# A change to a kernel

A Trainium2 kernel in Tile for eight cores. Each change is traced through the code before it is run; then its result is given, and at the end why.

## The inputs

From the reference program:

~~~python
D_MODEL = 1024
BATCH = 1
SEQ = 512
DEPTH = 1
HEAD_DIM = 64
RWKV_HEADS = 8
ATTN_HEADS = 8
RWKV_WIDTH = RWKV_HEADS * HEAD_DIM
ATTN_WIDTH = ATTN_HEADS * HEAD_DIM
D_MIX = RWKV_WIDTH + ATTN_WIDTH
DECAY_RANK = 64
ICLR_RANK = 64
MOBA_BLOCK = 256
MOBA_TOPK = 3
Q_CHUNK = 32
RMS_EPS = 1e-6
GN_EPS = 64e-5
NEG = -1e30
N_RWKV_COLS = 3 * RWKV_WIDTH + DECAY_RANK + ICLR_RANK
N_ATTN_COLS = 3 * ATTN_WIDTH
D_IN_PROJ = N_RWKV_COLS + N_ATTN_COLS + D_MIX
RWKV_SPLITS = (RWKV_WIDTH, 2 * RWKV_WIDTH, 3 * RWKV_WIDTH, 3 * RWKV_WIDTH + DECAY_RANK)
kernel_name = "hymba_rwkv7_moba_alibi_sandwich"
_drawn_inputs = setup_float32
def setup_float32(seed: int = 0) -> dict:
    key = jax.random.key(0)
    ks = jax.random.split(key, 16)
    L, D = DEPTH, D_MODEL
    nrm = jax.random.normal
    return {
        "x": nrm(ks[0], (BATCH, SEQ, D), jnp.float32),
        "g_pre": 1.0 + 0.05 * nrm(ks[1], (L, D), jnp.float32),
        "w_in": nrm(ks[2], (L, D, D_IN_PROJ), jnp.float32) * D ** -0.5,
        "tshift_mu": jax.random.uniform(ks[3], (L, N_RWKV_COLS), jnp.float32),
        "w0": jax.random.uniform(ks[4], (L, RWKV_WIDTH), jnp.float32, -6.0, 1.0),
        "w2": nrm(ks[5], (L, DECAY_RANK, RWKV_WIDTH), jnp.float32) * 0.5 * DECAY_RANK ** -0.5,
        "a0": 0.1 * nrm(ks[6], (L, RWKV_WIDTH), jnp.float32),
        "a2": nrm(ks[7], (L, ICLR_RANK, RWKV_WIDTH), jnp.float32) * 0.5 * ICLR_RANK ** -0.5,
        "k_k": 0.85 + 0.05 * nrm(ks[8], (L, RWKV_WIDTH), jnp.float32),
        "k_a": 1.0 + 0.05 * nrm(ks[9], (L, RWKV_WIDTH), jnp.float32),
        "r_k": 0.1 * nrm(ks[10], (L, RWKV_HEADS, HEAD_DIM), jnp.float32),
        "lnx_w": 1.0 + 0.05 * nrm(ks[11], (L, RWKV_WIDTH), jnp.float32),
        "lnx_b": 0.02 * nrm(ks[12], (L, RWKV_WIDTH), jnp.float32),
        "w_out": nrm(ks[13], (L, D_MIX, D), jnp.float32) * D_MIX ** -0.5,
        "g_post": 1.0 + 0.05 * nrm(ks[14], (L, D), jnp.float32),
    }
def setup_float32(seed=0):
    import zlib
    import numpy as np
    out = dict(_drawn_inputs(seed))
    spreads = {}
    factors = {'w2': 3.408, 'lnx_b': 4.393}
    for name, (base, spread) in spreads.items():
        noise = np.random.default_rng([zlib.crc32(name.encode()), seed]).standard_normal(out[name].shape)
        drawn = base * np.exp(spread * noise) if base else spread * noise
        out[name] = __import__('jax').numpy.asarray(drawn.astype(out[name].dtype))
    for name, factor in factors.items():
        out[name] = (out[name] * factor).astype(out[name].dtype)
    return out
def setup_inputs():
    return {k: jnp.asarray(v).astype(jnp.bfloat16) for k, v in setup_float32(0).items()}
~~~

## The kernel

This version passes the check below. Parts that the changes do not touch are left out, as marked.

~~~python
import numpy as np
import ml_dtypes
import concourse.bass as bass
from concourse import mybir
AX = ("core_a", "core_b", "hbm")
BF = mybir.dt.bfloat16
FH = mybir.dt.bfloat16
F32 = mybir.dt.float32
ACTF = mybir.ActivationFunctionType
ALU = mybir.AluOpType
T, D, HD, C = 512, 1024, 64, 64
DEC = float(np.exp(-0.5) / 2.0)
NEG = -1e30
RMS_EPS, GN_EPS = 1e-6, 64e-5
GROUPS = [list(range(8))]
# ... lines 16 to 27 left out
def _consts():
# ... lines 29 to 38 left out
    c["mD"] = up.T & same8
    c["mM"] = up.T & same64 & ~same8
    c["mS"] = up & same64
    c["mI"] = (p[:, None] <= p[None]) & same64
    c["neg"] = np.where(p[None] > p[:, None], NEG, 0.0)
    c["negT"] = np.where(p[:, None] > p[None], NEG, 0.0)
    c["II"] = np.vstack([np.eye(64)] * 2)
    tri = np.zeros((128, 2, 65))
    for b in range(2):
        tri[64 * b:64 * b + 64, b, 1:] = np.triu(np.ones((64, 64)))
    c["tri"] = tri.reshape(128, 130)
    c["mh"] = np.repeat((p[:, None] // 64 == np.arange(2)[None]).astype(float), 64, axis=1)
    names, offs, o = [], {}, 0
    for k, v in c.items():
        offs[k] = (o, v.shape[1])
        o += v.shape[1]
    return np.concatenate([np.asarray(v, dtype=np.float64) for v in c.values()], axis=1).astype(ml_dtypes.bfloat16), offs
def kernel(tc, ins, outs):
    nc = tc.nc
    x, win_d, wout_d, out = ins["x"], ins["w_in"], ins["w_out"], outs[0]
    carr, coff = _consts()
    cdram = nc.inline_tensor(carr, name="cst")
    s_ = np.arange(512)
    al = np.stack([np.stack([np.where(s_ >= 256, 256.0, 0.0), s_ % 256]) * 2.0 ** -(h + 1) for h in range(8)])
    idd = nc.inline_tensor(np.eye(128).astype(ml_dtypes.bfloat16), name="idd")
    alib = nc.inline_tensor(al.reshape(16, 512).astype(ml_dtypes.bfloat16), name="alib")
    rmp = nc.inline_tensor(np.tile(np.arange(65) - 64.0, 4)[None].astype(ml_dtypes.bfloat16), name="rmp")
    with nc.allow_low_precision(reason="bf16 factors"), tc.sbuf_pool(name="sb", bufs=1) as sb, tc.psum_pool(name="ps", bufs=1) as pp:
        def S(shape, dt=BF, name=None):
            return sb.tile(shape, dt, name=name)
        xt = [S([128, 1024], BF, f"xt{i}") for i in range(4)]
        id_t = S([128, 128], BF, "id_t")
        g8 = S([8, 128], BF, "g8")
        cst = S([128, carr.shape[1]], BF, "cst_sb")
        def cs(k, p0=0, p1=128):
            if k == "ident":
                return id_t[p0:p1, :]
            o, n = coff[k]
            return cst[p0:p1, o:o + n]
        def wsrc(base):
            return win_d[0, :, bass.ds(pid * 64 + base, 64)].rearrange("(kt p) c -> p kt c", p=128)
        L = nc.sync.dma_start
        for i in range(4):
            L(out=xt[i][:], in_=x[0, 128 * i:128 * i + 128, :])
        wwd = S([128, 8, 128], BF, "wwd")
        L(out=wwd[:], in_=win_d[0, :, 1536:1664].rearrange("(kt p) c -> p kt c", p=128))
        L(out=id_t[:], in_=idd[:, :])
        L(out=g8[:], in_=ins["g_pre"][0, :].rearrange("(k p) -> k p", p=128))
        pid = nc.sync.partition_id()
        mu = ins["tshift_mu"]
        pvA = S([4, 128], BF, "pvA")
        L(out=pvA[3:4, :], in_=mu[0:1, 1536:1664])
        for half in range(2):
            L(out=pvA[0:3, 64 * half:64 * half + 64], in_=mu[0, 0:1536].rearrange("(j c) -> j c", c=512)[:, bass.ds(pid * 64, 64)])
        wk = [S([128, 8, 64], BF, f"wk{g}") for g in range(3)]
        for g, base in enumerate([512, 0, 1024]):
            L(out=wk[g][:], in_=wsrc(base))
        w2a = S([65, 64], BF, "w2a")
        L(out=w2a[0:64, :], in_=ins["w2"][0, :, :])
        L(out=w2a[64:65, :], in_=ins["w0"][0:1, :])
        a2a = S([128, 64], BF, "a2a")
        L(out=a2a[64:128, :], in_=ins["a2"][0, :, :])
        pvB = S([6, 128], BF, "pvB")
        for row, s0 in enumerate([ins["k_k"][0:1, :], ins["a0"][0:1, :], ins["k_a"][0:1, :], ins["r_k"][0, 0:1, :], ins["lnx_w"][0:1, :], ins["lnx_b"][0:1, :]]):
            L(out=pvB[row:row + 1, 0:64], in_=s0)
        ramp = S([1, 260], BF, "ramp")
        L(out=ramp[:], in_=rmp[:, :])
        L(out=cst[:], in_=cdram[:, :])
        kat = S([66, 512], BF, "kat")
        qat = S([66, 512], BF, "qat")
        wq = S([128, 8, 320], BF, "wq")
        for n, base in enumerate([1664, 2176, 2688, 3200, 3712]):
            L(out=wq[:, :, 64 * n:64 * n + 64], in_=wsrc(base))
        L(out=kat[64:66, :], in_=alib[bass.ds(pid * 2, 2), :])
        xr = S([128, 2, 256], BF, "xr")
        gpB = S([128, 256], BF, "gpB")
        for q in range(4):
            qs, qc = slice(32 * q, 32 * q + 32), slice(256 * q, 256 * q + 256)
            L(out=xr[qs], in_=x[0, :, qc].rearrange("(h t) c -> t h c", h=2)[bass.ds(pid * 32, 32)])
            L(out=gpB[qs, :], in_=ins["g_post"][0:1, qc].broadcast_to([32, 256]))
        wo = S([128, 8, 1024], BF, "wo")
        L(out=wo[0:64], in_=wout_d[0, 0:512, :].rearrange("(h p) c -> p h c", p=64))
        L(out=wo[64:128], in_=wout_d[0, 512:1024, :].rearrange("(h p) c -> p h c", p=64))
        mm = nc.tensor.matmul
        act = nc.scalar.activation
        V, G, A_ = nc.vector, nc.gpsimd, nc.scalar
        ET = mybir.EngineType
# ... lines 126 to 132 stand in the diff
        ones = S([1, 64], BF, "ones")
        V.memset(ones[:], 1.0)
        mhalf = S([128, 4], F32, "mhalf")
        V.memset(mhalf[:], -0.5)
        V.memset(qat[64:66, :], 1.0)
        gne = S([128, 1], F32, "gne")
        G.memset(gne[:], GN_EPS)
        rme = S([128, 1], F32, "rme")
        G.memset(rme[:], 4 * RMS_EPS)
        def warm(n, name):
            wp = PS([128, 512], F32, name, "a")
            for _ in range(n):
                mm(wp[:], lhsT=zer[:, 0:128], rhs=zer[:], start=True, stop=True)
        gT = S([128, 8], F32, "gT")
        xT = [S([128, 514], BF, f"xT{kt}") for kt in range(8)]
        for kt in range(8):
            G.memset(xT[kt][:, 0:2], 0.0)
        ssa = [S([128, 1], F32, f"ssa{i}") for i in range(4)]
        ssv = [S([128, 1], F32, f"ssv{i}") for i in range(4)]
        rs = [S([128, 1], F32, f"rs{i}") for i in range(4)]
        sqj = [S([128, 512], BF, f"sqj{i}") for i in range(2)]
        xh = [S([128, 1024], BF, f"xh{i}") for i in range(4)]
        mc = S([128, 4], F32, "mc")
        mc1 = S([128, 4], F32, "mc1")
        pc = S([128, 6], F32, "pc")
        bd1s = S([128, 128], BF, "bd1s")
        pch = S([128, 6], F32, "pch")
        pch1 = S([128, 6], F32, "pch1")
        wdm = [S([128, 256], BF, f"wdm{h}") for h in range(2)]
        thw = [S([65, 256], BF, f"thw{h}") for h in range(2)]
        for h in range(2):
            G.memset(thw[h][64:65, :], 1.0)
        wdt = [S([128, 256], BF, f"wdt{h}") for h in range(2)]
        th = S([128, 4, 64], BF, "th")
        ta = S([128, 256], BF, "ta")
        Ep = S([128, 4, 65], BF, "Ep")
        En = S([128, 4, 65], BF, "En")
        sqk, kkn, bm, kmul, kb, kp, nb, Bt, Kt = (S([128, 256], BF, n) for n in ("sqk", "kkn", "bm", "kmul", "kb", "kp2", "nb", "Bt", "Kt"))
        n2c = S([128, 4], F32, "n2c")
        rin = S([128, 4], BF, "rin")
        Q = S([128, 2, 3, 128], BF, "Q")
        quadf = S([128, 128], F32, "quadf")
        v4 = lambda t: t[:].rearrange("p (a b c) -> p a b c", a=2, b=2)
        e4 = lambda t, o: t[:, :, o:o + 64].rearrange("p (a b) c -> p a b c", a=2)
        qv = Q[:].rearrange("p a q (b c) -> p a q b c", b=2)
        pt, pm = {}, {}
        def sumsq(i):
            act(sqj[0][:], xt[i][:, 0:512], ACTF.Square, scale=1.0 / 32.0, accum_out=ssa[i][:])
            V.scalar_tensor_tensor(sqj[1][:], xt[i][:, 512:1024], 1.0 / 1024.0, xt[i][:, 512:1024], ALU.mult, ALU.mult, accum_out=ssv[i][:])
            V.tensor_scalar(ssv[i][:], ssv[i][:], ssa[i][:], RMS_EPS, ALU.add, ALU.add)
            G.tensor_tensor(rs[i][:], ssv[i][:], mhalf[:, 0:1], ALU.pow)
        def tps(hf, kt):
            return (tp0, tp1)[hf][kt // 4][:, kt % 4]
        def norm(i):
            V.tensor_scalar(xh[i][:], xt[i][:], rs[i][:], None, ALU.mult)
            for kt in range(8):
                nc.tensor.transpose(tps(i // 2, kt)[:, 128 * (i % 2):128 * (i % 2) + 128], xh[i][:, 128 * kt:128 * kt + 128], ident)
        def evac(hf, kts, eng):
            for kt in kts:
                o = xT[kt][:, 2 + 256 * hf:258 + 256 * hf]
                if eng is V:
# ... lines 194 to 200 stand in the diff
                mm(wdp[:], lhsT=wwd[:, kt, :], rhs=xT[kt][:, 1 + 256 * h:258 + 256 * h], start=n == 0, stop=n == 7)
        def wd_mix(h):
            act(wdt[h][:], pt["wd", h][:, 1:257], ACTF.Copy, scale=col(mc1, 3))
            V.scalar_tensor_tensor(wdm[h][:], pt["wd", h][:, 0:256], col(mc, 3), wdt[h][:], ALU.mult, ALU.add)
            act(thw[h][0:64, :], wdm[h][0:64, :], ACTF.Tanh)
        def proj(g, name, ns=range(8)):
            if g not in pt:
                pt[g] = PS([128, 257], F32, name)
            for n in ns:
                for h in range(2):
                    mm(pt[g][H2[h], :], lhsT=wk[g][:, KT[n], :], rhs=xT[KT[n]][:, 1 + 256 * h:258 + 256 * h], start=n == 0, stop=n == 7)
        def mix_a(g, prm, name):
            pm[g] = S([128, 256], BF, name + "t"), S([128, 256], BF, name + "m")
            act(pm[g][0][:], pt[g][:, 1:257], ACTF.Copy, scale=col(mc1, prm))
        def mix_b(g, prm):
            V.scalar_tensor_tensor(pm[g][1][:], pt[g][:, 0:256], col(mc, prm), pm[g][0][:], ALU.mult, ALU.add)
            return pm[g][1]
        DT = [S([128, 2, 128], BF, f"DT{h}") for h in range(2)]
        Dm = [S([128, 2, 128], BF, f"Dm{h}") for h in range(2)]
        Mm = [S([128, 2, 128], BF, f"Mm{h}") for h in range(2)]
        YT = [S([128, 2, 128], BF, f"YT{h}") for h in range(2)]
        BM = [S([128, 2, 256], BF, f"BM{h}") for h in range(2)]
        LakT = [S([128, 2, 128], BF, f"LakT{h}") for h in range(2)]
# ... lines 224 to 235 stand in the diff
            norm(0)
            gT_p = PS([128, 8], BF, "gTp", "a")
            nc.tensor.transpose(gT_p[:], g8[:], cs("ident", 0, 8)[:, 0:8])
            warm(2, "warm1")
            sumsq(2)
            V.tensor_copy(gT[:], gT_p[:])
# ... lines 242 to 257 stand in the diff
                    G.tensor_copy(Q[:, i2, 2, 64 * j:64 * j + 64], cs("II"))
            G.tensor_copy(quadf[:], cs("quad"))
            wd_mm(0)
            wd_mix(0)
            wd_mm(1)
            wd_mix(1)
            pvU_p = PS([128, 6], BF, "pvUp", "a")
            proj(0, "kp")
            mix_a(0, 1, "kp")
            proj(1, "rp")
            mix_a(1, 0, "rp")
            nc.tensor.transpose(pvU_p[:], pvB[:], cs("ident", 0, 6)[:, 0:6])
            V.tensor_copy(pc[:], pvU_p[:])
# ... lines 271 to 283 stand in the diff
            V.tensor_scalar(kkn[:], km[:], col(pc, 0), None, ALU.mult)
            cu = PS([128, 260], F32, "cu")
            for h in range(2):
                mm(cu[H2[h], :], lhsT=ones[:], rhs=ramp[:], start=True, stop=False)
# ... lines 288 to 308 stand in the diff
            V.tensor_tensor(qv[:, :, 0], v4(kkn), e4(Ep, 0), ALU.mult)
            V.tensor_tensor(v4(Bt), v4(nb), e4(En, 1), ALU.mult)
# ... lines 311 to 318 stand in the diff
                    mm(P3[h][:, i2, :], lhsT=Q[H2[h], i2, 0, :], rhs=Bt[H2[h], cc], start=True, stop=True)
                    mm(P1[h][:, i2, :], lhsT=Bt[H2[h], cc], rhs=rq, start=True, stop=True)
            def gram2(h):
                P2.append(PS([128, 2, 256], F32, f"P2{h}"))
                for i2 in range(2):
                    cc = slice(128 * i2, 128 * i2 + 128)
                    rq = Q[H2[h], i2, 0:2, :].rearrange("p a b -> p (a b)")
                    mm(P2[h][:, i2, :], lhsT=Kt[H2[h], cc], rhs=rq, start=True, stop=True)
            gram(0)
            gram(1)
            for h in range(2):
                V.tensor_tensor(Dm[h][:], P3[h][:], mb("mD"), ALU.mult)
                V.tensor_tensor(DT[h][:], P1[h][:, :, 0:128], mb("mDT"), ALU.mult)
# ... lines 332 to 386 stand in the diff
            vcp = [PS([128, 2, 64], F32, f"vcp{h}") for h in range(2)]
            for h in range(2):
# ... lines 389 to 549 stand in the diff
            ysq = S([128, 256], BF, f"ysq{h}")
            yP = S([128, 256], BF, f"yP{h}")
            t1 = S([128, 256], BF, f"t1{h}")
            lnv = S([128, 256], F32, f"lnv{h}")
            rg = S([128, 256], BF, f"rg{h}")
            act(ysq[hp, :], yps[h][hp, :], ACTF.Square, scale=0.125)
            V.tensor_tensor(yP[hp, :], yps[h][hp, :], Pg[hp, :], ALU.mult)
            var = PS([128, 256], F32, f"var{h}", "r")
            mm(var[hp, :], lhsT=cs("bd1", 64 * h, 64 * h + 64)[:, hp], rhs=ysq[hp, :], start=True, stop=True)
            act(lnv[hp, :], var[hp, :], ACTF.Ln, bias=gne[hp, :])
            act(rg[hp, :], lnv[hp, :], ACTF.Exp, scale=-0.5)
            V.tensor_tensor(t1[hp, :], yP[hp, :], rg[hp, :], ALU.mult)
            V.tensor_tensor(ysh[h][0:64, :], t1[hp, :], Qg[hp, :], ALU.add)
        def exchange(h):
            yalls[h] = yall = S([128, 8, 32], BF, f"yall{h}")
            with tc.collective(replica_groups=GROUPS, shared_outs=[yall[:]], sems=1) as cc:
                (rv,) = cc.sems
                inc = cc.remote_dma_broadcast_einops(yall[:], ysh[h][:].rearrange("p (s f) -> p s f", s=8), remote_sem=rv, rearrange="R p S f -> S p R f")
                cc.wait_inc(rv, inc, acquire=[yall[:]])
        def tail(h):
            yall = yalls[h]
            op = PS([128, 256], F32, f"op{h}", "r")
            for j in range(8):
                for q in range(4):
                    mm(op[32 * q:32 * q + 32, :], lhsT=yall[:, j, :], rhs=wo[:, j, 256 * q:256 * q + 256], start=j == 0, stop=j == 7, tile_position=(0, 32 * q))
# ... lines 575 to 581 stand in the diff
            orr = S([128, 1], F32, f"orr{h}")
            act(orr[:], ol[:], ACTF.Exp, scale=-0.5)
            res = S([128, 256], F32, f"res{h}")
            V.scalar_tensor_tensor(res[:], op[:], orr[:], gpB[:], ALU.mult, ALU.mult)
            fin = S([128, 256], BF, f"fin{h}")
            V.tensor_tensor(fin[:], res[:], xr[:, h], ALU.add)
            fall = S([128, 8, 256], BF, f"fall{h}")
            with tc.collective(replica_groups=GROUPS, shared_outs=[fall[:]], sems=1) as cc:
                (rv,) = cc.sems
                inc = cc.remote_dma_broadcast_einops(fall[:], fin[:], remote_sem=rv, repeat="R p f -> S p R f")
                cc.wait_inc(rv, inc, acquire=[fall[:]])
            for q in range(4):
# ... lines 594 to 603 stand in the diff
        tail(1)
~~~

## The check

Each version is built for the chip and then run in the instruction-level simulator with its race detector on. The run must end, and the outputs must be finite and agree with the reference within bounds. A version can fail by a data race, a semaphore race, a deadlock, NaN or inf, wrong values, a read of memory that it has not written, or a refusal by the build. The simulator fills memory that was never written with NaN and refuses most reads of bytes that still belong to an earlier tile. Tile gives a tile its slot at its first write; tiles of one tag take their slots in the order in which the code first writes them, while other ready work may be reordered; a deadlock over slots is found when the kernel is built.

## Change 1, to the kernel above

~~~diff
--- before.py
+++ after.py
@@ -126,7 +126,7 @@
         col = lambda t, i: t[:, i:i + 1]
         H2 = (slice(0, 64), slice(64, 128))
         def PS(shape, dt=F32, name=None, tag="r"):
-            return pp.tile(shape, dt, name=name, tag=tag, bufs={"r": 3, "i": 3, "a": 2}[tag])
+            return pp.tile(shape, dt, name=name, tag=tag, bufs={"r": 6, "a": 2}[tag])
         ident = cs("ident")
         zer = S([128, 512], BF, "zer")
         V.memset(zer[:], 0.0)
@@ -194,7 +194,7 @@
                     V.tensor_scalar(o, tps(hf, kt), col(gT, kt), None, ALU.mult)
                 else:
                     act(o, tps(hf, kt), ACTF.Copy, scale=col(gT, kt))
-        KT = (0, 1, 3, 2, 5, 6, 4, 7)
+        KT = (0, 4, 1, 5, 2, 6, 3, 7)
         def wd_mm(h):
             pt["wd", h] = wdp = PS([128, 257], F32, f"wdp{h}")
             for n, kt in enumerate(KT):
@@ -224,12 +224,133 @@
         MrkT = [S([128, 2, 128], BF, f"MrkT{h}") for h in range(2)]
         rbu = [S([128, 2, 128], BF, f"rbu{h}") for h in range(2)]
         p3u = [S([128, 2, 128], BF, f"p3u{h}") for h in range(2)]
-        p2u = [S([128, 2, 256], BF, f"p2u{h}") for h in range(2)]
+        p2u = [S([128, 2, 128], BF, f"p2u{h}") for h in range(2)]
+        p2v = [S([128, 2, 128], BF, f"p2v{h}") for h in range(2)]
         def mb(k):
             return cs(k).unsqueeze(1).broadcast_to([128, 2, 128])
+        done, todo, post = set(), [], []
+        live = [0]
+        def gap(us):
+            while todo:
+                cost, need, new, fn = todo[0]
+                if cost > us + 0.04 or not need <= done or (new and live[0] >= 2):
+                    return
+                todo.pop(0)
+                live[0] += new
+                us -= cost
+                fn()
+        def flush(dve, act_):
+            left = {"v": dve, "a": act_, "g": 9.0}
+            for it in list(post):
+                eng, cost, need, tag, free, fn = it
+                if cost > left[eng] + 0.04 or not need <= done:
+                    left[eng] = -1.0
+                    continue
+                post.remove(it)
+                left[eng] -= cost
+                fn()
+                live[0] -= free
+                if tag:
+                    done.add(tag)
+        PG = {}
+        def alloc(name, shape, dt=F32):
+            PG[name] = PS(shape, dt, name, "a")
+        vo = S([128, 4, 65], BF, "vo")
+        G.memset(vo[:, :, 64:65], 1.0)
+        nm = S([128, 4], BF, "nm")
+        pT = [S([128, 512], BF, f"pT{j}") for j in range(4)]
+        gt = {g: (S([128, 256], BF, g + "t"), S([128, 256], BF, g + "g")) for g in ("gr", "ga")}
+        gr, ga = gt["gr"][1], gt["ga"][1]
+        Pg, Qg, rk, bonv, ql = (S([128, 256], BF, n) for n in ("Pg", "Qg", "rk", "bonv", "ql"))
+        orc = S([128, 4], F32, "orc")
+        on = S([128, 4, 64], BF, "on")
+        ysh = [S([128, 256], BF, f"ysh{h}") for h in range(2)]
+        E = frozenset
+        def T(cost, fn, need=(), new=0):
+            todo.append((cost, E(need), new, fn))
+        def P(eng, cost, fn, need=(), tag=None, free=0):
+            post.append((eng, cost, E(need), tag, free, fn))
+        def q_mm(kt):
+            if kt == 0:
+                alloc("qkp", [128, 512])
+            mm(PG["qkp"][:], lhsT=wq[:, kt, 0:128], rhs=xT[kt][:, 2:514], start=kt == 0, stop=kt == 7)
+            if kt == 7:
+                P("a", .48, lambda: act(qat[0:64, :], PG["qkp"][0:64, :], ACTF.Copy, scale=0.125))
+                P("a", .48, lambda: act(kat[0:64, :], PG["qkp"][64:128, :], ACTF.Copy), tag="kat", free=1)
+        def v_mm(i, j):
+            if i == 0 and j == 0:
+                alloc("vap", [128, 4, 64])
+            for kt in range(4 * j, 4 * j + 4):
+                mm(PG["vap"][:, i, :], lhsT=xT[kt][:, 2 + 128 * i:130 + 128 * i], rhs=wq[:, kt, 128:192], start=kt == 0, stop=kt == 7)
+            if i == 3 and j == 1:
+                P("a", .26, lambda: act(vo[:, :, 0:64], PG["vap"][:], ACTF.Copy), tag="vo", free=1)
+        def g_mm(g, o, kt):
+            if kt == 0:
+                alloc(g, [128, 256])
+            for h in range(2):
+                mm(PG[g][H2[h], :], lhsT=wq[:, kt, o:o + 64], rhs=xT[kt][:, 2 + 256 * h:258 + 256 * h], start=kt == 0, stop=kt == 7)
+            if kt == 7:
+                P("a", .26, lambda: act(gt[g][0][:], PG[g][:], ACTF.Tanh, scale=0.5), tag=g + "t")
+                P("v", .34, lambda: V.scalar_tensor_tensor(gt[g][1][:], gt[g][0][:], 1.0, PG[g][:], ALU.add, ALU.mult), need=(g + "t",), tag=g, free=1)
+                if g == "gr":
+                    P("g", .6, lambda: G.tensor_scalar(Pg[:], gr[:], col(pc, 4), None, ALU.mult), need=("gr",), tag="Pg")
+        def lp_mm(i):
+            alloc(f"lp{i}", [128, 512])
+            lp, n = PG[f"lp{i}"], 128 * i + 128
+            mm(lp[:, 0:n], lhsT=qat[:, 128 * i:128 * i + 128], rhs=kat[:, 0:n], start=True, stop=False)
+            mm(lp[:, 128 * i:n], lhsT=ident, rhs=cs("neg"), start=False, stop=True)
+            P("v", (.2, .33, .47, .6)[i], lambda: V.tensor_reduce(nm[:, i:i + 1], lp[:, 0:n], mybir.AxisListType.X, ALU.max, negate=True), tag=f"nm{i}", free=1)
+        def lt_a(j):
+            alloc(f"lt{j}", [128, 512])
+            lp, o = PG[f"lt{j}"], 128 * j
+            mm(lp[:, o:512], lhsT=kat[:, o:o + 128], rhs=qat[:, o:512], start=True, stop=False)
+        def lt_b(j):
+            lp, o = PG[f"lt{j}"], 128 * j
+            mm(lp[:, o:o + 128], lhsT=ident, rhs=cs("negT"), start=False, stop=False)
+            for i in range(j, 4):
+                mm(lp[:, 128 * i:128 * i + 128], lhsT=nm[:, i:i + 1].broadcast_to([128, 128]), rhs=ident, start=False, stop=i == 3)
+            P("a", (.48, .37, .26, .16)[j], lambda: act(pT[j][:, o:512], lp[:, o:512], ACTF.Exp), tag=f"pT{j}", free=1)
+        def bon_mm():
+            alloc("bon", [128, 256])
+            mm(PG["bon"][:], lhsT=bd1s[:], rhs=rk[:], start=True, stop=True)
+            P("v", .34, lambda: V.tensor_tensor(bonv[:], PG["bon"][:], vm[:], ALU.mult), tag="bonv", free=1)
+            P("g", .6, lambda: G.tensor_scalar(ql[:], bonv[:], col(pc, 5), None, ALU.add), need=("bonv",), tag="ql")
+            P("g", .6, lambda: G.tensor_tensor(Qg[:], ql[:], gr[:], ALU.mult), need=("ql", "gr"), tag="Qg")
+        def ov_mm(i):
+            if i == 0:
+                alloc("ov", [128, 4, 65])
+            for j in range(i + 1):
+                mm(PG["ov"][:, i, :], lhsT=pT[j][:, 128 * i:128 * i + 128], rhs=vo[:, j], start=j == 0, stop=j == i)
+            if i == 3:
+                P("v", .09, lambda: V.reciprocal(orc[:], PG["ov"][:, :, 64]), tag="orc")
+                P("v", .34, lambda: V.tensor_tensor(on[:], PG["ov"][:, :, 0:64], orc[:].unsqueeze(2).broadcast_to([128, 4, 64]), ALU.mult), need=("orc",), tag="on", free=1)
+        def on_mm():
+            alloc("onT", [128, 2, 128], BF)
+            for i in range(4):
+                nc.tensor.transpose(PG["onT"][H2[i // 2], i % 2, :], on[:, i, :], ident)
+            for h in range(2):
+                P("v", .2, lambda h=h: V.tensor_tensor(ysh[h][64:128, :], PG["onT"][H2[h]].rearrange("p a b -> p (a b)"), ga[H2[h], :], ALU.mult), need=("ga",), tag=f"at{h}", free=h)
+        for kt in range(8):
+            T(.22, lambda kt=kt: q_mm(kt), new=kt == 0)
+        for i in range(4):
+            for j in range(2):
+                T(.13, lambda i=i, j=j: v_mm(i, j), new=i == 0 and j == 0)
+        for kt in range(8):
+            T(.13, lambda kt=kt: g_mm("gr", 192, kt), new=kt == 0)
+        for kt in range(8):
+            T(.13, lambda kt=kt: g_mm("ga", 256, kt), new=kt == 0)
+        for i in (3, 2, 1, 0):
+            T(.07 * i + .15, lambda i=i: lp_mm(i), need=("kat",), new=1)
+        for j in range(4):
+            T(.22 - .05 * j, lambda j=j: lt_a(j), need=("kat",), new=1)
+            T(.28 - .06 * j, lambda j=j: lt_b(j), need=("nm0", "nm1", "nm2", "nm3"))
+        T(.13, bon_mm, need=("rk", "vm"), new=1)
+        for i in range(4):
+            T(.05 * i + .05, lambda i=i: ov_mm(i), need=("vo", "pT0", "pT1", "pT2", "pT3"), new=i == 0)
+        T(.25, on_mm, need=("on",), new=1)
         with tc.manual_schedule(engines={ET.PE, ET.Activation, ET.DVE, ET.Pool}):
             warm(11, "warm0")
-            tp0 = [PS([128, 4, 256], BF, f"tp0{q}", "i") for q in range(2)]
+            tp0 = [PS([128, 4, 256], BF, f"tp0{q}", "r") for q in range(2)]
             tp1 = [PS([128, 4, 256], BF, f"tp1{q}", "r") for q in range(2)]
             sumsq(0)
             sumsq(1)
@@ -242,16 +363,16 @@
             norm(1)
             warm(2, "warm2")
             sumsq(3)
-            evac(0, (0, 2, 4, 6, 7), A_)
+            evac(0, (0, 1, 2, 3), A_)
             norm(2)
             norm(3)
             pvT_p = PS([128, 4], BF, "pvTp", "a")
             nc.tensor.transpose(pvT_p[:], pvA[:], cs("ident", 0, 4)[:, 0:4])
-            evac(0, (1, 3, 5), V)
-            evac(1, (0, 2, 4), A_)
+            evac(0, (4, 5, 6, 7), V)
+            evac(1, (0, 1, 2, 3), A_)
             V.tensor_copy(mc[:], pvT_p[:])
             V.tensor_scalar(mc1[:], mc[:], -1.0, 1.0, ALU.mult, ALU.add)
-            evac(1, (1, 3, 5, 6, 7), V)
+            evac(1, (4, 5, 6, 7), V)
             G.tensor_copy(pvB[:, 64:128], pvB[:, 0:64])
             for i2 in range(2):
                 for j in range(2):
@@ -271,13 +392,14 @@
             V.tensor_scalar(pch[:], pc[:], 0.5, None, ALU.mult)
             G.tensor_scalar(bd1s[:], cs("bd1"), col(pc, 3), None, ALU.mult)
             V.tensor_scalar(pch1[:], pc[:], -0.5, 1.0, ALU.mult, ALU.add)
-            zp = PS([128, 4, 64], F32, "zp", "i")
+            zp = PS([128, 4, 64], F32, "zp")
             for i in range(4):
                 mm(zp[:, i, :], lhsT=thw[i // 2][:, 128 * (i % 2):128 * (i % 2) + 128], rhs=w2a[:], start=True, stop=True)
             act(th[:], zp[:], ACTF.Tanh, scale=0.5)
-            ap_ = PS([128, 256], F32, "ap", "a")
+            ap_ = PS([128, 256], F32, "ap")
             for h in range(2):
                 mm(ap_[H2[h], :], lhsT=a2a[64:128, :], rhs=wdm[h][64:128, :], start=True, stop=True)
+            gap(.44)
             km = mix_b(0, 1)
             act(sqk[:], km[:], ACTF.Square, scale=col(pc, 0))
             act(ta[:], ap_[:], ACTF.Tanh, scale=0.5, bias=col(pch, 1))
@@ -288,21 +410,24 @@
             for i2 in range(2):
                 for h in range(2):
                     mm(cu[H2[h], 130 * i2:130 * i2 + 130], lhsT=th[:, 2 * h + i2, :], rhs=cs("tri"), start=False, stop=i2 == 1)
+            gap(.44)
             act(Ep[:], cu[:].rearrange("p (b c) -> p b c", c=65), ACTF.Exp, scale=-DEC)
             act(En[:], cu[:].rearrange("p (b c) -> p b c", c=65), ACTF.Exp, scale=DEC)
             rm = mix_b(1, 0)
-            n2 = PS([128, 2, 2], F32, "n2", "i")
+            n2 = PS([128, 2, 2], F32, "n2")
             for i2 in range(2):
                 mm(n2[:, i2, :], lhsT=sqk[:, 128 * i2:128 * i2 + 128], rhs=cs("mh2"), start=True, stop=True)
             V.tensor_scalar(n2c[:], n2[:].rearrange("p a b -> p (a b)"), 1e-24, None, ALU.max)
             V.reciprocal(rin[:], n2c[:])
             proj(2, "vp", range(4))
-            rnb = PS([128, 256], F32, "rnb", "i")
+            rnb = PS([128, 256], F32, "rnb")
             for i2 in range(2):
                 for h in range(2):
                     mm(rnb[H2[h], 128 * i2:128 * i2 + 128], lhsT=rin[:, 2 * i2 + h:2 * i2 + h + 1].broadcast_to([128, 64]), rhs=ident, start=True, stop=True)
             proj(2, "vp", range(4, 8))
+            gap(.88)
             mix_a(2, 2, "vp")
+            flush(0, 1.0)
             V.tensor_scalar(bm[:], ta[:], -0.5, -0.5, ALU.mult, ALU.add)
             V.tensor_tensor(kb[:], kkn[:], bm[:], ALU.mult)
             V.tensor_tensor(nb[:], kb[:], rnb[:], ALU.mult)
@@ -311,8 +436,8 @@
             V.tensor_tensor(qv[:, :, 1], v4(rm), e4(Ep, 1), ALU.mult)
             P1, P2, P3 = [], [], []
             def gram(h):
-                P1.append(PS([128, 2, 256], F32, f"P1{h}", "ri"[h]))
-                P3.append(PS([128, 2, 128], F32, f"P3{h}", "ri"[h]))
+                P1.append(PS([128, 2, 256], F32, f"P1{h}"))
+                P3.append(PS([128, 2, 128], F32, f"P3{h}"))
                 for i2 in range(2):
                     cc = slice(128 * i2, 128 * i2 + 128)
                     rq = Q[H2[h], i2, 0:2, :].rearrange("p a b -> p (a b)")
@@ -332,55 +457,41 @@
                 act(p3u[h][:], P3[h][:], ACTF.Copy)
                 act(rbu[h][:], P1[h][:, :, 128:256], ACTF.Copy)
                 G.tensor_tensor(YT[h][:], DT[h][:], ident.unsqueeze(1).broadcast_to([128, 2, 128]), ALU.add)
-            def gate_mm(o, name):
-                p = PS([128, 256], F32, name, "a")
-                for kt in range(8):
-                    for h in range(2):
-                        mm(p[H2[h], :], lhsT=wq[:, kt, o:o + 64], rhs=xT[kt][:, 2 + 256 * h:258 + 256 * h], start=kt == 0, stop=kt == 7)
-                return p, S([128, 256], BF, name + "t"), S([128, 256], BF, name + "g")
-            def gate_tanh(g):
-                act(g[1][:], g[0][:], ACTF.Tanh, scale=0.5)
-            def gate_mul(g):
-                V.scalar_tensor_tensor(g[2][:], g[1][:], 1.0, g[0][:], ALU.add, ALU.mult)
-                return g[2]
+            gap(.85)
+            V.tensor_scalar(kmul[:], ta[:], col(pch, 2), col(pch1, 2), ALU.mult, ALU.add)
+            V.tensor_tensor(kp[:], km[:], kmul[:], ALU.mult)
             def prod_mm(name, lhsT, rhs, plus=None):
-                p = PS([128, 2, 2, 128], F32, f"{name}p", "i")
+                ps = []
                 for h in range(2):
+                    p = PS([128, 2, 128], F32, f"{name}p{h}")
+                    ps.append(p)
                     for i2 in range(2):
                         if plus is not None:
-                            mm(p[:, h, i2, :], lhsT=ident, rhs=plus[h][:, i2], start=True, stop=False)
-                        mm(p[:, h, i2, :], lhsT=lhsT[h][:, i2], rhs=rhs[h][:, i2], start=plus is None, stop=True)
-                return p
-            def prod(name, lhsT, rhs, plus=None):
-                p = prod_mm(name, lhsT, rhs, plus)
-                o = [S([128, 2, 128], BF, f"{name}{h}") for h in range(2)]
-                V.tensor_copy(o[0][:], p[:, 0])
-                act(o[1][:], p[:, 1], ACTF.Copy)
-                return o
-            grg = gate_mm(192, "grp")
+                            mm(p[:, i2, :], lhsT=ident, rhs=plus[h][:, i2], start=True, stop=False)
+                        mm(p[:, i2, :], lhsT=lhsT[h][:, i2], rhs=rhs[h][:, i2], start=plus is None, stop=True)
+                return ps, [S([128, 2, 128], BF, f"{name}{h}") for h in range(2)]
+            def evac2(po):
+                V.tensor_copy(po[1][0][:], po[0][0][:])
+                act(po[1][1][:], po[0][1][:], ACTF.Copy)
+                return po[1]
+            prod = lambda *a_, **k_: evac2(prod_mm(*a_, **k_))
             D2 = prod("D2", DT, Dm)
             D2T = prod("D2T", Dm, DT)
-            V.tensor_scalar(kmul[:], ta[:], col(pch, 2), col(pch1, 2), ALU.mult, ALU.add)
-            V.tensor_tensor(kp[:], km[:], kmul[:], ALU.mult)
             V.tensor_tensor(v4(Kt), v4(kp), e4(En, 1), ALU.mult)
             for h in range(2):
                 G.tensor_tensor(Mm[h][:], p3u[h][:], mb("mM"), ALU.mult)
+            gap(.4)
             AT = prod("AT", D2, YT, plus=YT)
             D4 = prod("D4", D2T, D2)
             gram2(0)
             gram2(1)
+            gap(.15)
             vm = mix_b(2, 2)
-            gate_tanh(grg)
-            for h in range(2):
-                act(p2u[h][:], P2[h][:], ACTF.Copy)
-                G.tensor_tensor(LakT[h][:], p2u[h][:, :, 0:128], mb("mS"), ALU.mult)
-            gag = gate_mm(256, "gap")
+            done.add("vm")
+            for h in range(2):
+                act(p2u[h][:], P2[h][:, :, 0:128], ACTF.Copy)
+                G.tensor_tensor(LakT[h][:], p2u[h][:], mb("mS"), ALU.mult)
             XdT = prod("XdT", D4, AT, plus=AT)
-            gr = gate_mul(grg)
-            for h in range(2):
-                G.tensor_tensor(BM[h][:, :, 0:128], rbu[h][:], mb("mI"), ALU.mult)
-                G.tensor_tensor(MrkT[h][:], p2u[h][:, :, 128:256], mb("mI"), ALU.mult)
-            gate_tanh(gag)
             Z = [S([128, 2, 128], BF, f"Z{h}") for h in range(2)]
             Kb = [S([128, 2, 128], BF, f"Kb{h}") for h in range(2)]
             Vc = [S([128, 2, 64], BF, f"Vc{h}") for h in range(2)]
@@ -389,161 +500,100 @@
                 for i2 in range(2):
                     mm(vcp[h][:, i2, :], lhsT=vm[H2[h], 128 * i2:128 * i2 + 128], rhs=cs("cmat", 64 * h, 64 * h + 64), start=True, stop=True)
                 act(Vc[h][:], vcp[h][:], ACTF.Copy)
-            mhb = cs("mh").rearrange("p (a b) -> p a b", a=2)
-            tA = [PS([128, 3, 128], BF, f"tA{i2}", "r") for i2 in range(2)]
+            V.tensor_tensor(rk[:], rm[:], kp[:], ALU.mult)
+            done.add("rk")
+            for h in range(2):
+                act(p2v[h][:], P2[h][:, :, 128:256], ACTF.Copy)
+            for h in range(2):
+                G.tensor_tensor(BM[h][:, :, 0:128], rbu[h][:], mb("mI"), ALU.mult)
+                G.tensor_tensor(MrkT[h][:], p2v[h][:], mb("mI"), ALU.mult)
+            gap(.25)
+            N1 = prod("N1", XdT, Mm)
+            N1T = prod("N1T", Mm, XdT)
+            flush(.35, .3)
+            tA = PS([128, 2, 3, 128], BF, "tA")
             for i2 in range(2):
                 cc = slice(128 * i2, 128 * i2 + 128)
-                nc.tensor.transpose(tA[i2][:, 0, :], Q[:, i2, 0, :], ident)
-                nc.tensor.transpose(tA[i2][:, 1, :], Bt[:, cc], ident)
-                nc.tensor.transpose(tA[i2][:, 2, :], Kt[:, cc], ident)
-            for i2 in range(2):
-                for h in range(2):
-                    V.tensor_copy(Z[h][:, i2, 0:64], tA[i2][:, 0, H2[h]])
-            N1 = prod("N1", XdT, Mm)
-            N1T = prod("N1T", Mm, XdT)
-            ga = gate_mul(gag)
-            lv = PS([128, 2, 2, 64], F32, "lv", "i")
+                nc.tensor.transpose(tA[:, i2, 0, :], Q[:, i2, 0, :], ident)
+                nc.tensor.transpose(tA[:, i2, 1, :], Bt[:, cc], ident)
+                nc.tensor.transpose(tA[:, i2, 2, :], Kt[:, cc], ident)
+            for h in range(2):
+                V.tensor_copy(Z[h][:, :, 0:64], tA[:, :, 0, H2[h]])
+            lv = PS([128, 2, 2, 64], F32, "lv")
             for h in range(2):
                 for i2 in range(2):
                     mm(lv[:, h, i2, :], lhsT=LakT[h][:, i2], rhs=Vc[h][:, i2], start=True, stop=True)
                 act(Z[h][:, :, 64:128], lv[:, h], ACTF.Copy)
-            qkp = PS([128, 512], F32, "qkp", "a")
-            for kt in range(8):
-                mm(qkp[:], lhsT=wq[:, kt, 0:128], rhs=xT[kt][:, 2:514], start=kt == 0, stop=kt == 7)
+            gap(.2)
             N2 = prod("N2", N1T, N1)
             N2T = prod("N2T", N1, N1T)
-            act(qat[0:64, :], qkp[0:64, :], ACTF.Copy, scale=0.125)
-            V.tensor_copy(kat[0:64, :], qkp[64:128, :])
             B0 = prod("B0", XdT, Z)
-            vap = PS([128, 4, 64], F32, "vap", "a")
-            def vap_mm(i):
-                for kt in range(8):
-                    mm(vap[:, i, :], lhsT=xT[kt][:, 2 + 128 * i:130 + 128 * i], rhs=wq[:, kt, 128:192], start=kt == 0, stop=kt == 7)
-            nm = S([128, 4], BF, "nm")
-            lps = {}
-            def lp_mm(i):
-                lps[i] = lp = PS([128, 512], F32, f"lp{i}", "a")
-                n = 128 * i + 128
-                mm(lp[:, 0:n], lhsT=qat[:, 128 * i:128 * i + 128], rhs=kat[:, 0:n], start=True, stop=False)
-                mm(lp[:, 128 * i:n], lhsT=ident, rhs=cs("neg"), start=False, stop=True)
-            def lp_max(i):
-                V.tensor_reduce(nm[:, i:i + 1], lps[i][:, 0:128 * i + 128], mybir.AxisListType.X, ALU.max, negate=True)
-            pT = [S([128, 512], BF, f"pT{j}") for j in range(4)]
-            lts = {}
-            def lt_mm(j):
-                o = 128 * j
-                lts[j] = lp = PS([128, 512], F32, f"lt{j}", "a")
-                mm(lp[:, o:512], lhsT=kat[:, o:o + 128], rhs=qat[:, o:512], start=True, stop=False)
-                mm(lp[:, o:o + 128], lhsT=ident, rhs=cs("negT"), start=False, stop=False)
-                for i in range(j, 4):
-                    mm(lp[:, 128 * i:128 * i + 128], lhsT=nm[:, i:i + 1].broadcast_to([128, 128]), rhs=ident, start=False, stop=i == 3)
-            def lt_exp(j):
-                act(pT[j][:, 128 * j:512], lts[j][:, 128 * j:512], ACTF.Exp)
-            for i in range(4):
-                vap_mm(i)
-            for i2 in range(2):
-                for h in range(2):
-                    V.tensor_tensor(BM[h][:, i2, 128:256].rearrange("p (g c) -> p g c", g=2), tA[i2][:, 1, H2[h]].unsqueeze(1).broadcast_to([128, 2, 64]), mhb, ALU.mult)
+            flush(.35, .3)
+            gap(.45)
+            mhb = cs("mh").rearrange("p (a b) -> p a b", a=2).unsqueeze(1).broadcast_to([128, 2, 2, 64])
+            def spread(o, k, h):
+                V.tensor_tensor(o.rearrange("p i (g c) -> p i g c", g=2), tA[:, :, k, H2[h]].unsqueeze(2).broadcast_to([128, 2, 2, 64]), mhb, ALU.mult)
+            N4T = prod("N4T", N2, N2T)
             B1 = prod("B1", N1T, B0, plus=B0)
-            N4T = prod("N4T", N2, N2T)
-            vo = S([128, 4, 65], BF, "vo")
-            G.memset(vo[:, :, 64:65], 1.0)
-            act(vo[:, :, 0:64], vap[:], ACTF.Copy)
-            lp_mm(3)
-            lp_mm(2)
+            flush(.5, .4)
+            gap(.4)
             B2 = prod("B2", N2T, B1, plus=B1)
-            lp_max(3)
+            for h in range(2):
+                spread(BM[h][:, :, 128:256], 1, h)
+            flush(.35, .4)
+            gap(.4)
+            yps = [PS([128, 256], F32, f"yp{h}") for h in range(2)]
+            for h in range(2):
+                mm(yps[h][H2[h], :], lhsT=zer[:, 0:64], rhs=zer[:, 0:256], start=True, stop=False)
             XZ = prod("XZ", N4T, B2, plus=B2)
-            for i2 in range(2):
-                for h in range(2):
-                    V.tensor_tensor(Kb[h][:, i2].rearrange("p (g c) -> p g c", g=2), tA[i2][:, 2, H2[h]].unsqueeze(1).broadcast_to([128, 2, 64]), mhb, ALU.mult)
+            for h in range(2):
+                spread(Kb[h][:], 2, h)
             WC = S([64, 8], F32, "WC")
             wcs = float(np.exp(-DEC * 64))
             for h in range(2):
                 V.tensor_scalar(WC[:, 4 * h:4 * h + 4], Ep[H2[h], :, 64], wcs, None, ALU.mult)
-            ysh = [S([128, 256], BF, f"ysh{h}") for h in range(2)]
+            flush(.0, .4)
+            gap(.3)
             GR = [S([64, 2, 256], BF, f"GR{h}") for h in range(2)]
             HW = [S([64, 4, 64], F32, f"HW{h}") for h in range(2)]
-            hps = PS([64, 8, 64], F32, "hp")
             gps = [PS([64, 2, 256], F32, f"gr{h}") for h in range(2)]
-            for h in range(2):
-                for c in range(4):
-                    i2, hh = c // 2, c % 2
-                    mm(hps[:, 4 * h + c, :], lhsT=Kb[h][:, i2, 64 * hh:64 * hh + 64], rhs=Vc[h][:, i2], start=True, stop=False)
-                    mm(hps[:, 4 * h + c, :], lhsT=BM[h][:, i2, 128 + 64 * hh:192 + 64 * hh], rhs=XZ[h][:, i2, 64:128], start=False, stop=True)
-                for i2 in range(2):
-                    mm(gps[h][:, i2, :], lhsT=cs("ident")[:, H2[h]], rhs=Q[:, i2, 1:3, :].rearrange("p a b -> p (a b)"), start=True, stop=False)
-                    mm(gps[h][:, i2, :], lhsT=XZ[h][:, i2, 0:64], rhs=BM[h][:, i2, :], start=False, stop=True)
-                act(GR[h][:], gps[h][:], ACTF.Copy)
-                V.tensor_tensor(HW[h][:], hps[:, 4 * h:4 * h + 4], WC[:, 4 * h:4 * h + 4].unsqueeze(2).broadcast_to([64, 4, 64]), ALU.mult)
-                if h == 0:
-                    ST = [S([64, 64], BF, f"ST{c}") for c in range(8)]
-                    V.tensor_copy(ST[1][:], HW[0][:, 0, :])
-            nc.scalar.preload_act_table_set("natural_log_exp_and_others")
-            yps = [PS([128, 256], F32, f"yp{h}", "i") for h in range(2)]
+            hps = [PS([64, 4, 64], F32, f"hp{h}") for h in range(2)]
+            ST = [S([64, 64], BF, f"ST{c}") for c in range(8)]
             def y_init(h):
-                mm(yps[h][H2[h], :], lhsT=zer[:, 0:64], rhs=zer[:, 0:256], start=True, stop=False)
                 for i2 in range(2):
                     o = yps[h][H2[h], 128 * i2:128 * i2 + 128]
                     mm(o, lhsT=XZ[h][:, i2, 64:128], rhs=BM[h][:, i2, 0:128], start=False, stop=False)
                     mm(o, lhsT=Vc[h][:, i2], rhs=MrkT[h][:, i2], start=False, stop=False)
-            Pg = S([128, 256], BF, "Pg")
-            Qg = S([128, 256], BF, "Qg")
-            rk = S([128, 256], BF, "rk")
-            bonv = S([128, 256], BF, "bonv")
-            orc = S([128, 4], F32, "orc")
-            on = S([128, 4, 64], BF, "on")
-            att = {}
-            def fill(c):
-                if c == 1:
-                    y_init(0)
-                    lp_max(2)
-                    lp_mm(1)
-                    lp_mm(0)
-                if c == 2:
-                    lp_max(1)
-                    lp_max(0)
-                    V.tensor_tensor(rk[:], rm[:], kp[:], ALU.mult)
-                    V.tensor_scalar(Pg[:], gr[:], col(pc, 4), None, ALU.mult)
-                if c == 3:
-                    lt_mm(0)
-                    lt_mm(1)
-                    lt_exp(0)
-                    lt_exp(1)
-                    y_init(1)
-                if c == 4:
-                    lt_mm(2)
-                    lt_exp(2)
-                    lt_mm(3)
-                    lt_exp(3)
-                if c == 5:
-                    bon = PS([128, 256], F32, "bon", "a")
-                    mm(bon[:], lhsT=bd1s[:], rhs=rk[:], start=True, stop=True)
-                    V.tensor_tensor(bonv[:], bon[:], vm[:], ALU.mult)
-                    V.scalar_tensor_tensor(Qg[:], bonv[:], col(pc, 5), gr[:], ALU.add, ALU.mult)
-                    att["ov"] = ov = PS([128, 4, 65], F32, "ov", "a")
-                    for i in range(4):
-                        for j in range(i + 1):
-                            mm(ov[:, i, :], lhsT=pT[j][:, 128 * i:128 * i + 128], rhs=vo[:, j], start=j == 0, stop=j == i)
-                if c == 6:
-                    ov = att["ov"]
-                    V.reciprocal(orc[:], ov[:, :, 64])
-                    V.tensor_tensor(on[:], ov[:, :, 0:64], orc[:].unsqueeze(2).broadcast_to([128, 4, 64]), ALU.mult)
-                    att["onT"] = onT = PS([128, 2, 128], BF, "onT", "a")
+            for h in range(2):
+                for i2 in range(2):
+                    mm(gps[h][:, i2, :], lhsT=cs("ident")[:, H2[h]], rhs=Q[:, i2, 1:3, :].rearrange("p a b -> p (a b)"), start=True, stop=False)
+                    mm(gps[h][:, i2, :], lhsT=XZ[h][:, i2, 0:64], rhs=BM[h][:, i2, :], start=False, stop=True)
+                for c in range(4):
+                    i2, hh = c // 2, c % 2
+                    mm(hps[h][:, c, :], lhsT=Kb[h][:, i2, 64 * hh:64 * hh + 64], rhs=Vc[h][:, i2], start=True, stop=False)
+                    mm(hps[h][:, c, :], lhsT=BM[h][:, i2, 128 + 64 * hh:192 + 64 * hh], rhs=XZ[h][:, i2, 64:128], start=False, stop=True)
+                act(GR[h][:], gps[h][:], ACTF.Copy)
+                V.tensor_tensor(HW[h][:], hps[h][:], WC[:, 4 * h:4 * h + 4].unsqueeze(2).broadcast_to([64, 4, 64]), ALU.mult)
+                if h == 0:
+                    V.tensor_copy(ST[1][:], HW[0][:, 0, :])
+            y_init(0)
             for c in range(1, 8):
                 h, i2, hh = c // 4, (c % 4) // 2, c % 2
                 if c < 7:
-                    sp = PS([64, 64], F32, f"sp{c}", "r")
+                    sp = PS([64, 64], F32, f"sp{c}")
                     mm(sp[:], lhsT=GR[h][:, i2, 128 + 64 * hh:192 + 64 * hh], rhs=ST[c][:], start=True, stop=True)
                     V.scalar_tensor_tensor(ST[c + 1][:], sp[:], WC[:, c:c + 1], HW[h][:, c % 4, :], ALU.mult, ALU.add)
-                fill(c)
                 mm(yps[h][H2[h], 128 * i2 + 64 * hh:128 * i2 + 64 * hh + 64], lhsT=ST[c][:], rhs=GR[h][:, i2, 64 * hh:64 * hh + 64], start=False, stop=c % 4 == 3)
-            onT = att["onT"]
-            for i in range(4):
-                nc.tensor.transpose(onT[H2[i // 2], i % 2, :], on[:, i, :], ident)
-            ONT = onT[:].rearrange("p a b -> p (a b)")
-        def att_gate(h):
-            V.tensor_tensor(ysh[h][64:128, :], ONT[H2[h], :], ga[H2[h], :], ALU.mult)
+                if c == 3:
+                    y_init(1)
+                flush(.35, .5)
+                gap(.3)
+            while todo or post:
+                n = 4 * len(todo) + len(post)
+                flush(9, 9)
+                gap(9)
+                assert 4 * len(todo) + len(post) < n
+            nc.scalar.preload_act_table_set("natural_log_exp_and_others")
         yalls = {}
         def gn(h):
             hp = H2[h]
@@ -575,7 +625,7 @@
             oss = S([128, 1], F32, f"oss{h}")
             osj = S([128, 256], BF, f"osj{h}")
             act(osj[:], op[:], ACTF.Square, accum_out=oss[:])
-            tot = PS([128, 1], F32, f"tot{h}", "i")
+            tot = PS([128, 1], F32, f"tot{h}")
             mm(tot[:], lhsT=quadf[:], rhs=oss[:], start=True, stop=True)
             ol = S([128, 1], F32, f"ol{h}")
             act(ol[:], tot[:], ACTF.Ln, bias=rme[:])
@@ -594,10 +644,8 @@
                 nc.sync.dma_start(
                     out=out[0, 256 * h:256 * h + 256, 256 * q:256 * q + 256].rearrange("(r t) c -> t r c", t=32),
                     in_=fall[32 * q:32 * q + 32])
-        att_gate(0)
         gn(0)
         exchange(0)
-        att_gate(1)
         gn(1)
         exchange(1)
         tail(0)
~~~

### Trace

1. The hunks, in order.
 - `PS`: tags become "r" with 6 slots and "a" with 2; tag "i" is gone.
 - `KT` is reordered.
 - `p2u` is halved and `p2v` added; queues `todo`/`post` with `gap`/`flush` are added, and the attention and gate work becomes closures on tag "a".
 - `tp0` moves to "r".
 - `evac` splits are now per bank.
 - `zp`, `ap`, `n2`, `rnb`, `P1`, `P3` move to "r", with gaps inserted.
 - `prod_mm` makes one bank per h.
 - `tA` is one tile; `spread` is new; `hps` is split in two; `yps` opens earlier.
 - The chain loop calls `flush`/`gap`, then drains.
 - `tot` moves to "r"; `att_gate` is removed.

2. Tag "i": does any caller still pass it? `tp0` passes "r"; `tot`, `zp`, `n2`, `rnb`, `yps` use the default; `P1.append(PS([128, 2, 256], F32, f"P1{h}"))` has no third tag; `alloc` passes "a". No lookup fails. 6 + 2 = 8 banks of 2 KiB. The largest tiles, `tp0` (1024 bf16) and `gps` (512 fp32), are 2048 bytes each.

3. Tag "r": can a first write need a slot that only later work frees? In emission order:
 - `tp00, tp01, tp10, tp11` hold 4, and `wdp0, wdp1` make 6. `kp` and `rp` come after every `evac` and `wd_mix`.
 - At `ap_`: kp, rp, zp, ap. At `rnb`: cu, n2, vp, rnb, with rp and cu already read by instructions placed earlier.
 - At the grams: vp, P1 and P3 twice, so 5; rnb was read by `nb` before.
 - D2's tiles come after `Dm`, `DT`, `p3u`, `rbu`. With P2: vp or XdT, then P2 pair + XdT pair + vcp pair = 6. `p2v` empties P2 before N1.
 - At XZ: tA + yps pair + XZ pair = 5. Then yps pair + gps0, hps0, gps1, hps1 = 6; XZ and tA had their last reads earlier.
 - `sp1` follows `act(GR...)` and `HW`.
 Never above 6.

4. Does that count survive strict rotation? vp is read last by `vm = mix_b(2, 2)`, while the sixth tile after it is D2p0, whose evacuation precedes `vm` on VectorE. Likewise tA is six tiles ahead of B0p0. Rotation would block; slots taken from whichever are free would not. Tile allocates from a free pool, so D2p0 takes a slot such as that of rnb. This remains the thinnest support.

5. Tag "a": does `live` match the real holders? `gap` refuses when `new and live[0] >= 2`, and `free` sits on the last reader of each tile: the second qkp copy, the `vap` copy, the gate multiply, `nm`, `pT`, `bonv`, `on`, `at1`. In `on_mm`, `free=h` gives 0 then 1. Within one engine, a skipped item sets `left[eng] = -1.0`, so later items of that engine stay behind it. pvUp is read by `V.tensor_copy(pc...)` before the first gap. The tiles held never exceed 2.

6. The queue by hand.
 - `gap(.44)`, `gap(.44)`, `gap(.88)` at .22 each emit 2, 2, 4: all eight `q_mm`. `flush(0, 1.0)` takes .48 + .48; "kat" is done and live is 0.
 - `gap(.85)` emits six `v_mm`; `gap(.4)` emits the last two and gr's kt 0, live 2. `gap(.15)` gives kt 1, `gap(.25)` kt 2 and 3.
 - `flush(.35, .3)` then copies vap, so live is 1.
 - Final drain: n = 4·todo + post. One pop lowers n by 4 and adds at most 3 posts (`gr` or `bon`). Every need has a producer earlier in the queues; "vm" and "rk" are added outright. The assertion holds.

7. Do closures bind rightly? Loop lambdas take `kt=kt`, `i=i`, `j=j`, `h=h`; the inner lambdas use function parameters. `vm` and `rk` are kernel locals, assigned before "vm" and "rk" enter `done`. Local `T` and `P` shadow nothing that the printed kernel uses before them.

8. Accumulation broken by interleaving? The bank-wide clear of a start matmul is the Trainium skill's PSUM rule, per bank and quadrant. `v_mm` runs i=0 j=0,1 before i=1, so each group closes before the next starts in its bank. `g_mm` opens two groups on different quadrants. `lt_a` and `lt_b` may be separated, but only other banks are written between. yps starts once with `zer`, and every later write has `start=False`; `y_init(1)` is issued at c=3, before the first chain write at c=4. Sums are kept.

9. `spread` operands: `tA[:, :, k, H2[h]].unsqueeze(2)` is [128,2,2,64] with steps (384, 0, 1); `mhb` has (0, 64, 1); `o` has (256, 64, 1). Is that too many dims? The Vector two-tensor layout is stated as three 3-D patterns, and partitions are counted apart from the step pairs, so three free dims fit. Only tA is in PSUM, within the skill's one-PSUM-input limit for VectorE. Other Vector ops (gate multiply, `bonv`, `on`) likewise have one PSUM input.

10. Pool operands: `Pg`, `ql`, `Qg` read `gr`, `bonv`, `pc`, all SBUF, so GpSimd's lack of PSUM access is respected. `ql` adds one bf16 rounding, which is small.

11. Writers before readers.
 - `vo` column 64 is a memset, the rest is the vap copy, and `ov_mm` needs "vo".
 - `pT[j]` columns from 128j on are written; `ov_mm` reads j ≤ i only.
 - `kat` rows 64–65 come by DMA, and qat's by memset.
 - `p2u` serves LakT and `p2v` serves MrkT, with shapes [128,2,128].
 - `Kt` precedes `gram2`, `kp` precedes `rk`.
 - `ysh[h][64:128]` is written by `on_mm`'s posts, all flushed before `exchange(0)`; `gn` needs `Pg` and `Qg`, also drained.
 No stale read appears.

12. Bank conflicts: `evac` now gives ScalarE the kt 0–3 bank and VectorE the 4–7 bank; elsewhere Tile orders same-bank accesses. SBUF grows by `ql` alone, 512 bytes. The table preload now follows all Tanh and Exp and precedes Ln.

13. Weighing: no certain fault is found. The riskiest new access is the D2p0 (and B0p0) write while vp (or tA) stays live, closed by the free-pool slot choice with at most 6 holders. The forecast is a pass, with slot deadlock as the residual risk.

Verdict before the run: it passes the check (chance of passing: 79 in 100).

### Result

The version passed the check.

## Why change 1 passed

A near version read memory that it had not written, or went out of bounds:

~~~text
concourse.bass_interp.WorkerFailure: Worker process crashed during simulation: 1 (exit code 1), 2 (exit code 1), 3 (exit code 1), 4 (exit code 1), 5 (exit code 1), 6 (exit code 1), 7 (exit code 1), 8 (exit code 1)
Worker 1 raised RuntimeError: Attempt to read data for sbuf tensor vo_263 (id: 111) accessed memory that's partially uninitialized
(The other workers' errors are in this exception's `raised`, and on stderr.)
~~~

From that version to this one:

~~~diff
--- before.py
+++ after.py
@@ -257,4 +257,5 @@
             PG[name] = PS(shape, dt, name, "a")
         vo = S([128, 4, 65], BF, "vo")
+        G.memset(vo[:, :, 64:65], 1.0)
         nm = S([128, 4], BF, "nm")
         pT = [S([128, 512], BF, f"pT{j}") for j in range(4)]
~~~

The rewrite deletes the attention block that created `vo` and set its last column, and rebuilds that work as queued closures. The easiest thing to lose was that column. `vo` is `[128, 4, 65]`. The queued copy `act(vo[:, :, 0:64], PG["vap"][:], ACTF.Copy)` writes columns 0 to 63 of each of the four groups, and the tag "vo" marks only that copy. `ov_mm` reads `rhs=vo[:, j]`, all 65 columns, and `V.reciprocal(orc[:], PG["ov"][:, :, 64])` uses column 64 of the result as the softmax denominator. The `need` sets therefore cannot protect column 64.

The line that does is `G.memset(vo[:, :, 64:65], 1.0)` beside the new allocation. It is traced before every queued matmul, and Tile tracks the write against the later read. In the kernel before the change, the same memset stood just ahead of the `vap` copy.

The near version differs by this one line. Its run stopped with `sbuf tensor vo_263` "partially uninitialized", which fits 64 of 65 columns written; the refused read is likely `ov_mm`, as the message names no instruction. The deciding rule, that every byte such a matmul reads must have been written, comes from the check and the message. What a chip would return from the unset column was not run.

The trace in hindsight. Step 11 decided it: "`vo` column 64 is a memset, the rest is the vap copy". Two details elsewhere are false. Step 9, "`o` has (256, 64, 1)", holds for `BM[h][:, :, 128:256]` only; for `Kb[h][:]`, shaped [128, 2, 128], the steps are (128, 64, 1). Step 12, "follows all Tanh and Exp", is wrong: the Exp into `rg` and the Exp into `orr` both come after the preload.

Step 4 rested on a reading of the slot allocator. Its counts are right: D2p0 is the sixth "r" tile after `vp`, and B0p0 the sixth after `tA`. The build found no deadlock, which settles that doubt for this kernel. The drain assertion and the three-free-dim `spread` operands of step 9 also went through.

To carry over. When a block is moved into deferred closures, list every writer of each tile it filled, constant columns included, and check that each survives: a completion tag set by one partial write does not cover the rest of the tile.
